# A change to a kernel

A Trainium2 kernel in raw Bass. Each change is traced through the code before it is run; then its result is given, and at the end why.

## The inputs

From the reference program:

~~~python
D_MODEL = 1024
BATCH = 1
SEQ = 512
DEPTH = 2
RET_HEADS = 4
RET_DK = 128
RET_DV = 128
RET_CHUNK = 128
ROPE_BASE = 10000.0
GDN_HEADS = 4
GDN_DK = 128
GDN_DV = 128
GDN_CHUNK = 64
SHORT_CONV = 4
RET_WIDTH = RET_HEADS * RET_DV
GDN_WIDTH = GDN_HEADS * GDN_DV
MIX0_OUT = RET_WIDTH + GDN_WIDTH
MIX0_SPLITS = (RET_HEADS * RET_DK, RET_HEADS * RET_DK, RET_WIDTH, RET_WIDTH,
               GDN_HEADS * GDN_DK, GDN_HEADS * GDN_DK, GDN_WIDTH, GDN_WIDTH,
               GDN_HEADS, GDN_HEADS)
MIX0_IN = sum(MIX0_SPLITS)
D_RNN = D_MODEL
LRU_BLOCKS = 8
LRU_BLOCK = D_RNN // LRU_BLOCKS
LRU_CONV = 4
LRU_C = 8.0
D_FF = ((8 * D_MODEL // 3 + 127) // 128) * 128
FFN_CONV = 3
EPS = 1e-6
N_EVEN = (DEPTH + 1) // 2
N_ODD = DEPTH // 2
HEAD_DIM = 64
SB_HEADS = 8
SWA_HEADS = 8
SWA_KV_HEADS = 2
WINDOW = 128
BLOCK = 128
D_FF_2 = 4 * D_MODEL
ROPE_THETA = 10000.0
NORM_EPS = 1e-6
N_BRANCHES = 2
SB_WIDTH = SB_HEADS * HEAD_DIM
SWA_Q_WIDTH = SWA_HEADS * HEAD_DIM
def setup_inputs(seed=0):
    out = dict(first_inputs(seed))
    for name, value in second_inputs(seed + 1).items():
        if name != "x":
            out[name + "_2"] = value
    return out
def setup_inputs(seed=0):
    import zlib
    import numpy as np
    out = dict(_drawn_inputs(seed))
    spreads = {}
    factors = {'gdn_out_gain': 4.845,
     'lru_b_a': 8.0,
     'lru_b_x': 8.0,
     'ffn_conv_b': 4.536,
     'mix_norm_g_2': 4.674,
     'q_norm_g_2': 8.0,
     'k_norm_g_2': 8.0,
     'sinks_2': 8.0}
    for name, (base, spread) in spreads.items():
        noise = np.random.default_rng([zlib.crc32(name.encode()), seed]).standard_normal(out[name].shape)
        drawn = base * np.exp(spread * noise) if base else spread * noise
        out[name] = __import__('jax').numpy.asarray(drawn.astype(out[name].dtype))
    for name, factor in factors.items():
        out[name] = (out[name] * factor).astype(out[name].dtype)
    return out
~~~

## The kernel

This version passes the check below. Parts that the changes do not touch are left out, as marked.

~~~python
import numpy as np
import concourse.bass as bass
import concourse.mybir as mybir
F32 = mybir.dt.float32
F32R = mybir.dt.float32r
BF16 = mybir.dt.bfloat16
ALU = mybir.AluOpType
ACT = mybir.ActivationFunctionType
AX = mybir.AxisListType
P = 128
T = 512
D = 1024
KT = D // P
TC = T // P
# ... lines 15 to 30 left out
PARTS = KT // 2
# ... lines 32 to 37 left out
    cols, at = {}, 0
# ... lines 39 to 56 left out
PAIRS = 4
def beside_pairs(layer):
    merges = [("merge", layer, m, gate) for m in range(KEPT_GATES) for gate in range(2)]
    units = [("pair", layer, 0, 3)] + [("pair", layer, 1, n) for n in (3, 0, 1, 2)]
    units += [("pair", layer, 2, n) for n in (0, 3, 1, 2)] + merges[:1]
    return units + [("pair", layer, 3, n) for n in (0, 3, 1, 2)] + merges[1:]
def unit_order():
    units = [("ba",)] + [("mix", hd, n) for hd in range(HEADS) for n in range(8)]
# ... lines 65 to 75 left out
    for layer in range(LAYERS2):
# ... lines 77 to 109 left out
    def mark(self, *event):
        self.n += 1
        self.plan[event] = self.n
        return self.sem, 1
    def at(self, *event):
        return self.sem, self.plan.get(event, 1)
    def now(self):
        return self.sem, self.n
# ... lines 118 to 120 left out
    def mark(self):
        return self.sem, 1
    def at(self, u):
        return self.sem, u + 1
class Arena:
    def __init__(self, nc, name, base):
        self.nc, self.name, self.at = nc, name, base
    def take(self, name, shape, dt=F32):
        size = int(np.prod(shape[1:])) * (2 if dt == BF16 else 4)
        t = self.nc.alloc_sbuf_tensor_at(f"{name}_{self.name}", shape, dt, offset=self.at)
        self.at += -(-size // 32) * 32
        return t
class Kernel:
    def __init__(self, nc, plans, wstream, w_vec, w_con, xT, out):
        self.nc = nc
        self.wstream, self.w_vec, self.w_con, self.xT, self.out = wstream, w_vec, w_con, xT, out
        self.pe_done = Done(nc.alloc_semaphore("pe_done"), plans.setdefault("pe", {}))
        self.act_done = Done(nc.alloc_semaphore("act_done"), plans.setdefault("act", {}))
# ... lines 139 to 162 left out
        self.y_hi = sbuf("y_hi", [P, KT, T], F32R)
# ... lines 164 to 171 left out
        self.rstd = sbuf("rstd", [P, T])
# ... lines 173 to 175 left out
        self.bank = [nc.alloc_psum_tensor(f"bank{b}", [P, T], F32) for b in range(8)]
        self.ident, self.ones, self.halves = (self.con[:, CON[n][0]:CON[n][0] + P] for n in ("ident", "ones", "halves"))
    def vcol(self, name, i=0, n=1):
        at = VEC[name] + i
        return self.vec[:, at:at + n]
    def const(self, name):
        at, w = CON[name]
        return self.w_con[:, at:at + w]
def mixer_memory(k):
    take = Arena(k.nc, "mix", k.base).take
# ... lines 186 to 196 left out
    k.mg, k.mrot, k.k_sq = [take(n, [P, T]) for n in ("g", "rot", "k_sq")]
# ... lines 198 to 208 left out
    take = Arena(k.nc, "lru", k.base).take
# ... lines 210 to 214 left out
def attention_memory(k):
    arena = Arena(k.nc, "att", k.base)
    take = arena.take
    k.kept, k.zeros = take("kept", [P, 2, T + 8]), take("zeros", [P, 8])
    k.id_b, k.mask_b = take("id_b", [P, P], BF16), take("mask_b", [P, 5 * P], BF16)
    k.cos64, k.sin64 = take("cos", [P, T]), take("sin", [P, T])
    k.both_gains = take("both_gains", [P, KT])
    k.gates = take("gates", [P, KEPT_GATES, 2, T])
    shared = arena.at
    k.ffn_mem[1] = ffn_memory(k, arena)
    k.ssum2, k.masks = take("ssum2", [P, T]), take("masks", [P, 4 * P])
# ... lines 226 to 232 stand in the diff
    k.wk = k.wq
    k.rot = Arena(k.nc, "att", k.ssum_at).take("rot", [P, T])
    k.wvt = take("wvt", [P, TC, P])
    k.p_t, k.pT = take("p_t", [P, 2, T]), take("pT", [P, 2, T])
    k.st, k.rq = take("st", [P, 5, 2, 2]), take("rq", [P, 2, TC, 2])
    arena.at = shared
    k.g_t = take("g_t", [P, 2, 2, T])
    k.m_hi, k.m_lo = take("m_hi", [P, KT, T], F32R), take("m_lo", [P, KT, T], F32R)
    k.ak, k.wk_t = take("ak", [P, T]), take("wk_t", [P, T])
    arena.at = shared
    k.rel = take("rel", [P, 2, T])
def memory(k):
    k.ffn_mem = {0: ffn_memory(k, Arena(k.nc, "ffn", k.base))}
    mixer_memory(k)
    lru_memory(k)
    attention_memory(k)
class Fill:
    def __init__(self, units, piece):
        self.units, self.piece, self.at = list(units), piece, 0
    def part(self, n=1):
        for _ in range(n):
            if self.at < PARTS * len(self.units):
                n_unit, at = divmod(self.at, PARTS)
                self.piece(n_unit, self.units[n_unit], at)
                self.at += 1
    def rest(self):
        self.part(PARTS * len(self.units) - self.at)
# ... lines 260 to 262 left out
def interleave(*tasks):
    order = sorted((first + (last - first) * (i + 1) / n, j)
                   for j, (_, n, first, last) in enumerate(tasks) for i in range(n))
    for _, j in order:
        next(tasks[j][0], None)
    for steps, *_ in tasks:
        assert next(steps, None) is None
ROWS = PAIRS * TC
STEP = 6
STICK_SLOTS = STEP * (ROWS + 1) + 1
PAIR_SLOTS = STEP * TC
PART_AT = (10, 22)
WINDOW_SLOTS = PAIR_SLOTS * (PAIRS - 1) + PART_AT[1] + 11
def filling(fill, parts):
    for _ in range(parts - 1):
# ... lines 278 to 286 stand in the diff
def ret_scores(k, j):
    b, at = ((2, 0), (3, 0), (5, 0), (5, 2 * P))[j]
# ... lines 289 to 294 stand in the diff
    return k.bank[2 + half][:, 0:seen_keys(i)]
def wq_sums(k):
# ... lines 297 to 305 stand in the diff
    return slice(half * 64, half * 64 + 64)
def by_tile(x):
    return x[:].rearrange("p (c i) -> p c i", c=TC)
def pe_program(k):
    pe, bank = k.nc.tensor, k.bank
    act_done, dve_done, unit_done, lo_done = k.act_done, k.dve_done, k.unit_done, k.lo_done
    mark = k.pe_done.mark
    emptied = {}
    def product(dst, slot, b, rh, rl, start, stop):
        wh = k.w_hi[:, slot, b * P:b * P + P]
        wl = k.w_lo[:, slot, b * P:b * P + P]
        pe.matmul(dst, wh, rh, start=start, stop=False)
        pe.matmul(dst, wh, rl, start=False, stop=False)
        return pe.matmul(dst, wl, rh, start=False, stop=stop)
    def blocks(u, b, ks, xh, xl, K, made=None):
        if ks[0] == 0:
            pe.wait_ge(*lo_done.at(u))
            if b in emptied:
                by, event = emptied[b]
                pe.wait_ge(*by.at(*event))
# ... lines 326 to 345 left out
    def wave_by_tile(names, xh, xl, event, made, lags, between=None):
        begun, rest = names[:len(lags)], names[len(lags):]
        for kk in range(KT):
            pe.wait_ge(*dve_done.at(*made(kk)))
            for name, lag in zip(begun, lags):
                if kk >= lag:
                    blocks(UNIT[name], BANK[name], [kk - lag], xh, xl, KT)
        if between:
            between()
        for name, lag in zip(begun, lags):
            if lag:
                blocks(UNIT[name], BANK[name], range(KT - lag, KT), xh, xl, KT)
# ... lines 358 to 360 left out
    def sum_squares(dst, src, stage):
        pe.wait_ge(*(k.pool_done if stage == ("ffn", 0) else dve_done).at("ssum", stage, KT - 1))
        pe.matmul(dst, k.ones, src[:], start=True, stop=True).then_inc(*mark("norm", stage))
# ... lines 364 to 378 left out
    def fill_piece(n, name, at):
        u = UNIT[name]
        blocks(u, BANK[name], range(2 * at, 2 * at + 2), k.x_hi, k.x_lo, KT)
        if at == PARTS - 1:
            emptied[BANK[name]] = (dve_done, ("fill", u))
    first = Fill([("mix", 0, n) for n in range(2, 8)], fill_piece)
    first.part(4)
    pe.wait_ge(*dve_done.at("ba"))
    for c in range(TC):
        mm = pe.transpose(ch(bank[3], c), ch(k.mrot, c), k.ident)
# ... lines 389 to 404 left out
    def mixer_head(hd, fill):
# ... lines 406 to 443 left out
        for lev in range(1, LEVELS):
# ... lines 445 to 449 left out
            for j in {5: (0, 1), 6: (2, 3)}.get(lev, ()):
                pe.wait_ge(*{0: dve_done.at("rope", hd), 1: dve_done.at("vb", hd), 2: dve_done.at("attn", hd),
# ... lines 452 to 470 left out
            if lev == 2:
# ... lines 472 to 474 left out
                mm.then_inc(*mark("v_t", hd))
# ... lines 476 to 482 left out
        for c in range(TC):
# ... lines 484 to 486 left out
            pe.matmul(bank[6][:, 0:P], ch(mk, c), k.state[:], start=True, stop=True).then_inc(*mark("ws", hd, c))
# ... lines 488 to 501 left out
            pe.matmul(bank[4][:, 0:P], ch(k.kt, c), k.vnew[:], start=True, stop=True).then_inc(*mark("kv", hd, c))
            pe.matmul(ch(bank[7], c), k.vnew[:], ch(k.dec, c), start=False, stop=True).then_inc(*mark("o", hd, c))
# ... lines 504 to 507 left out
    def mix_out_piece(n, name, at):
# ... lines 509 to 513 left out
        if third == 0:
            by, event = emptied[b]
            pe.wait_ge(*by.at(*event))
# ... lines 517 to 527 left out
    for hd in range(HEADS):
        if hd + 1 < HEADS:
            mixer_head(hd, Fill([("mix", hd + 1, n) for n in range(8)], fill_piece))
        else:
            mixer_head(hd, Fill([("mix_out", n) for n in range(6)], mix_out_piece))
    for b, by, event in ((2, act_done, ("o_root", HEADS - 1)), (3, act_done, ("ret_root", HEADS - 1)),
                         (4, dve_done, ("state", HEADS - 1, TC)), (5, act_done, ("wt", HEADS - 1)),
                         (6, dve_done, ("vnew", HEADS - 1, TC - 1)), (7, dve_done, ("o", HEADS - 1))):
        emptied[b] = (by, event)
    for i, kk in enumerate(LATE_Y):
        for m in range(KT):
# ... lines 539 to 543 left out
            if i == 0:
                by, event = emptied[b]
                pe.wait_ge(*by.at(*event))
            mm = product(bank[b][:], u % SPLIT, 2 * (m % 4) + i, k.y_hi[:, kk, :], k.y_lo[:, kk, :], i == 0, i == 1)
# ... lines 548 to 550 left out
    def conv_ffn(layer):
        stage = ("ffn", layer)
        for first, n in FF_GROUPS:
# ... lines 554 to 562 left out
            wave([("down", layer, first, m) for m in range(KT)], k.y_hi, k.y_lo, "added",
# ... lines 564 to 567 left out
    def lru_ax(half, four):
# ... lines 569 to 571 left out
        for n in range(4 * four, 4 * four + 4):
# ... lines 573 to 576 left out
            mm = product(bank[4 + n % 4][:], u % SPLIT, n, k.y_hi[:, m, :], k.y_lo[:, m, :], True, True)
# ... lines 578 to 597 left out
    wave_by_tile([("lru_out", m) for m in range(KT)], k.y_hi, k.y_lo, "added", lambda kk: ("lru_y", kk), (0, 0))
    conv_ffn(1)
    def final_sums():
        pe.wait_ge(*dve_done.at("ssum2", "final", KT - 1))
        pe.matmul(bank[7][:], k.ones, k.ssum[:], start=True, stop=True)
        pe.matmul(bank[6][:], k.ones, k.ssum2[:], start=True, stop=True).then_inc(*mark("norm", "final"))
    def stick(layer):
# ... lines 605 to 611 stand in the diff
        def logits(g):
            i = row_tile(g)
# ... lines 614 to 620 stand in the diff
            for half in range(2):
                pe.matmul(ch(z_view(k, half, i), i), k.id_b[:], k.mask_b[:, 0:P], start=False,
# ... lines 623 to 634 stand in the diff
            if g % TC == 0 and g > 0:
                pe.wait_ge(*dve_done.at("att_y", layer, g // TC - 1))
            pe.wait_ge(*act_done.at("stick_wT", layer, g, 1))
# ... lines 638 to 658 stand in the diff
            yield
            yield
    def window(layer):
        def sums(m):
            pe.wait_ge(*act_done.at("wq_sq", layer, m))
            if m > 0:
                pe.wait_ge(*act_done.at("pT", layer, m - 1, 0))
            for n in range(TC):
                mm = pe.matmul(wq_sums(k)[:, n, :], ch(k.sq, n), k.halves[:, 0:P:64], start=True, stop=True)
            mm.then_inc(*mark("wq_sum", layer, m))
        def scores(m, part):
# ... lines 670 to 673 left out
            if part == 1 and m + 1 < PAIRS:
# ... lines 675 to 681 left out
            for n in (2 * part, 2 * part + 1):
                before = max(n - 1, 0) * P
                to = (n % 2 + 1) * 2 * P
                for half in range(2):
                    r = head_rows(half)
                    mm = pe.matmul(bank[6 + half][:, to - (n + 1) * P + before:to], k.wq[r, n * P:n * P + P], k.wk_t[r, before:(n + 1) * P],
                                   start=False, stop=n % 2 == 1, skip_group_check=True)
            mm.then_inc(*mark("scores", layer, m, part))
        def turned(m, part):
            pe.wait_ge(*dve_done.at("probs", layer, m, part))
            for half in range(2):
                for j in range(4):
                    mm = pe.transpose(ch(bank[6 + half], j), ch(k.p_t[:, half], j), k.ident)
            mm.then_inc(*mark("pT", layer, m, part))
        def output(m, part):
# ... lines 697 to 699 left out
            for at, (key, first, last, to) in enumerate(blocks):
                for half in range(2):
                    r = slice(half * 64, half * 64 + 64)
                    mm = pe.matmul(bank[6][r, to:to + (last - first) * P], k.wvt[:, key, r],
# ... lines 704 to 706 left out
        for slot in window_slots():
            for m, at in slot:
                if at == norm_slot(m, SUMS_AT):
                    sums(m)
                for part in range(2):
                    if at == PART_AT[part]:
                        scores(m, part)
                    if at == PART_AT[part] + 6:
                        turned(m, part)
                    if at == PART_AT[part] + 9:
                        output(m, part)
            yield
    def attention(layer):
# ... lines 720 to 722 left out
        first = Fill([("pair", layer, 0, n) for n in range(3)], fill_piece)
# ... lines 724 to 726 left out
            pe.wait_ge(*act_done.at("scale", ("att", 1)))
        for c in range(TC):
            mm = pe.transpose(ch(bank[7], c), ch(k.wo, c), k.ident)
        mm.then_inc(*mark("wv_t", layer))
# ... lines 731 to 737 stand in the diff
            for gate in range(2 if m >= KEPT_GATES else 0):
                project(("merge", layer, m, gate), k.x_hi, k.x_lo, "gate")
            u = UNIT["merge", layer, m, 2]
# ... lines 741 to 747 stand in the diff
                             b % 4 == 0, b % 4 == 3)
            mm.then_inc(*unit_done.mark())
    for layer in range(LAYERS2):
# ... lines 751 to 755 left out
        for g in range(MLP_GROUPS):
# ... lines 757 to 763 left out
            wave([("mlp_down", layer, g, m) for m in range(KT)], k.y_hi, k.y_lo, "added",
                 lambda kk: ("mlp_y", layer, g, kk))
def act_program(k):
    act, bank, vcol = k.nc.scalar, k.bank, k.vcol
    pe_done, act_done, dve_done, unit_done = k.pe_done, k.act_done, k.dve_done, k.unit_done
    hi_done, mark, now = k.hi_done, act_done.mark, act_done.now
    def w_split():
# ... lines 771 to 776 left out
        act.activation(k.w_hi[:, u % SPLIT, :], k.raw[:, u % RAW, :], ACT.Copy).then_inc(*hi_done.mark())
# ... lines 778 to 782 left out
    def inverse_root(dst, src, scale, *event):
        act.activation(dst, src, ACT.Ln, scale=scale, bias=k.eps_col[:]).then_inc(*mark())
        act.wait_ge(*now())
        act.activation(dst, dst, ACT.Exp, scale=-0.5).then_inc(*mark(*event))
# ... lines 787 to 792 left out
    def next_x(stage, m, gain, both_gains=False):
        act.activation(k.x_hi[:, m, :], k.h[:, m, :], ACT.Copy, scale=gain).then_inc(*mark("x_hi", stage, m))
# ... lines 795 to 797 left out
        if both_gains:
            if m >= 2:
                act.wait_ge(*dve_done.at("ssum2", stage, m - 1))
            act.activation(k.rstd[:] if m > 0 else k.ssum2[:], k.h[:, m, :], ACT.Square,
                           scale=vcol("norm_final", m)).then_inc(*mark("h_sq2", stage, m))
    def down(units, stage=None, gain=None, gain_at=0, both_gains=False):
        for m, name in enumerate(units):
            act.wait_ge(*unit_done.at(UNIT[name]))
            w_split()
            if stage:
                act.wait_ge(*dve_done.at("added", UNIT[name]))
                next_x(stage, m, k.both_gains[:, m:m + 1] if both_gains else vcol(gain, gain_at + m), both_gains)
# ... lines 810 to 814 left out
    for m in range(KT):
# ... lines 816 to 818 left out
        next_x("mix", m, vcol("norm_mix", m))
# ... lines 820 to 825 left out
    def fill_piece(n, name, at):
        if at == PARTS - 1:
            w_split()
    def taps(hd, j):
        dst, w0 = (k.mq, k.mk, k.mv)[j][hd % 2], hd * 4 + j * 16
# ... lines 831 to 835 left out
        act.activation(dst[:], k.mpad[j][:, 3:], ACT.Copy, scale=vcol("gdn_conv", w0 + 3)).then_inc(*mark())
        for s in range(3):
            act.activation(k.taps[s], k.mpad[j][:, s:s + T], ACT.Copy,
                           scale=vcol("gdn_conv", w0 + s)).then_inc(*mark("taps", hd, j))
# ... lines 840 to 855 left out
    act.activation(k.neg_a[:], vcol("a_log", 0, HEADS), ACT.Exp).then_inc(*mark("neg_a"))
# ... lines 857 to 871 left out
    def norm_root(hd, which):
        dst, b = (k.k_sq[:], 7) if which == "k" else (k.q_sq, 5 if hd > 0 else 3)
        act.wait_ge(*pe_done.at(which + "_sum", hd))
        inverse_root(dst, bank[b][:], 1.0, which + "_root", hd)
    for which in "kqv":
# ... lines 877 to 879 left out
    for which in "kq":
        norm_root(0, which)
    first.rest()
    def mixer_head(hd, fill):
# ... lines 884 to 886 left out
        at = CON["ret_decay"][0] + hd * T
# ... lines 888 to 896 left out
        act.activation(k.vt_r[:], by_tile(bank[2]), ACT.Copy).then_inc(*mark("vr_t", hd))
        fill.part(share[1])
        fill.part(share[2])
        for lev in range(1, LEVELS):
            act.wait_ge(*pe_done.at("xs", hd, lev))
            act.activation(k.xs[:], bank[4][:], ACT.Copy).then_inc(*mark("xs", hd, lev))
# ... lines 903 to 913 left out
        act.activation(k.mv[hd % 2][:], bank[4][:], ACT.Copy).then_inc(*mark("us", hd))
        act.activation(k.mk[hd % 2][:], bank[5][:], ACT.Copy).then_inc(*mark("wt", hd))
        for c in range(TC):
            fill.part()
            if c == 0:
# ... lines 919 to 922 left out
                act.activation(k.mrot[:], bank[2][:], ACT.Copy).then_inc(*mark("ret", hd))
# ... lines 924 to 932 left out
        act.activation(k.y_hi[:, hd, :], k.mrot[:], ACT.Copy).then_inc(*mark("mix_y", hd))
        act.wait_ge(*dve_done.at("o", hd))
        act.activation(k.y_hi[:, hd + HEADS, :], k.mv[hd % 2][:], ACT.Copy).then_inc(*mark("mix_y", hd + HEADS))
# ... lines 936 to 945 left out
    def conv_ffn(layer, next_stage, next_gain, next_at):
        norm(("ffn", layer))
        pad, cv = k.ffn_mem[layer]
        for first, n in FF_GROUPS:
            for i in range(first, first + n):
                for j in range(2):
# ... lines 952 to 957 left out
                    act.activation(cv[j][:], pad[j][:, 2:], ACT.Identity, scale=vcol("ffn_conv", m * 3 + layer * 132 + 2),
                                   bias=vcol("ffn_conv_b", m + layer * 44)).then_inc(*mark("tap", layer, i, j))
# ... lines 960 to 963 left out
                act.activation(k.y_hi[:, i - first, :], cv[1][:], ACT.Copy).then_inc(*mark("ffn_y", layer, i))
# ... lines 965 to 968 left out
    act.activation(k.c8[:, 0, :], vcol("lru_lambda", 0, LRU_TILES), ACT.Abs).then_inc(*mark())
# ... lines 970 to 976 left out
    def lru_tap(m):
        act.wait_ge(*dve_done.at("pad", UNIT["lru_x", m]))
        act.activation(k.xr[:, m, :], k.lpad[m % 2][:, 3:], ACT.Identity, scale=vcol("lru_conv", m * 4 + 3),
                       bias=vcol("lru_conv_b", m)).then_inc(*mark("lru_tap", m))
    def lru_x_hi(m):
        act.wait_ge(*dve_done.at("lru_conv", m))
        act.activation(k.y_hi[:, m, :], k.xr[:, m, :], ACT.Copy).then_inc(*mark("lru_xr", m))
# ... lines 984 to 1024 left out
    def lru_y(m):
        act.wait_ge(*dve_done.at("lru_out", m))
        act.activation(k.y_hi[:, m, :], k.xr[:, m, :], ACT.Copy).then_inc(*mark("lru_y", m))
# ... lines 1028 to 1079 left out
    for dst, name in ((k.masks[:, 0:P], "sb_mask"), (k.masks[:, P:4 * P], "swa_mask"), (k.cos64[:], "cos64"), (k.sin64[:], "sin64")):
        act.dma_start(dst, k.const(name)).then_inc(k.att_loaded, 16)
# ... lines 1082 to 1084 left out
    act.wait_ge(*pe_done.at("norm", "final"))
    inverse_root(k.rstd[:], bank[7][:], 1.0 / D, "rstd", "final")
    act.wait_ge(*dve_done.at("scale_sq"))
    inverse_root(k.scale[:], k.scale[:], 1.0 / D, "scale", "final")
# ... lines 1089 to 1103 stand in the diff
                    seen = seen_keys(row_tile(g - 1))
# ... lines 1105 to 1115 stand in the diff
                    act.wait_ge(*pe_done.at("z", layer, g, half))
                    if g >= 1:
                        act.wait_ge(*pe_done.at("stick_wT", layer, g - 1, half))
                    z = z_view(k, half, row_tile(g))
                    act.activation(k.keep[:, half, 0:seen], z, ACT.Sigmoid, scale=-1.0).then_inc(*mark())
                    act.activation(k.stick_w[:, half, 0:seen], z,
                                   ACT.Sigmoid).then_inc(*mark("stick_keep", layer, g, half))
            yield
            yield
    def window(layer):
        def squares(m):
            act.wait_ge(*dve_done.at("fill", UNIT["pair", layer, m, 3]))
            act.activation(k.sq, k.lands[3][:], ACT.Square).then_inc(*mark("wq_sq", layer, m))
        def exps(m, part):
            act.wait_ge(*dve_done.at("max", layer, m, part))
            for half in range(2):
                for n in range(2):
                    act.activation(k.p_t[:, half, n * 2 * P:n * 2 * P + 2 * P], bank[6 + half][:, n * 2 * P:n * 2 * P + 2 * P],
                                   ACT.Exp, scale=k.rq[:, m % 2, 2 * part + n, half:half + 1],
                                   bias=k.st[:, 1, half, n:n + 1], accum_out=k.st[:, 2, half, n:n + 1]).then_inc(*mark())
            act.activation(k.st[:, 3], k.st[:, 0], ACT.Exp).then_inc(*mark("exps", layer, m, part))
        def mean(m):
            act.wait_ge(*pe_done.at("wq_sum", layer, m))
            act.activation(k.rq[:, m % 2], wq_sums(k), ACT.Copy, scale=1.0 / 64).then_inc(*mark("wq_mean", layer, m))
        def root(m):
            act.wait_ge(*act_done.at("wq_mean", layer, m))
            inverse_root(k.rq[:, m % 2], k.rq[:, m % 2], 1.0, "wq_root", layer, m)
        for slot in window_slots():
            for m, at in slot:
                if at == norm_slot(m, SQUARES_AT):
                    squares(m)
                if at == norm_slot(m, SUMS_AT):
                    mean(m)
                for part in range(2):
                    if at == PART_AT[part] + 1:
                        ln_exp_tables()
                        if m == 0 and part == 0:
                            root(0)
                        if part == 1 and m + 1 < PAIRS:
                            root(m + 1)
                        exps(m, part)
                        sigmoid_tables()
                    if at == PART_AT[part] + 6:
                        act.wait_ge(*pe_done.at("pT", layer, m, part))
                        for half in range(2):
                            act.activation(k.pT[:, half, :], bank[6 + half][:], ACT.Copy).then_inc(*mark("pT", layer, m, part))
                    if at == PART_AT[part] + 9:
                        act.wait_ge(*pe_done.at("wo", layer, m, part))
                        act.activation(part_of(k.y_hi, m, part), bank[6][:, 0:2 * P],
                                       ACT.Copy).then_inc(*mark("part_y", layer, m, part))
            yield
    def attention(layer):
# ... lines 1168 to 1170 left out
        first = Fill([("pair", layer, 0, n) for n in range(3)], fill_piece)
        act.wait_ge(*dve_done.at("fill", UNIT["kv", layer, 1]))
        act.activation(k.sq, k.wk[:], ACT.Square).then_inc(*mark("wk_sq", layer))
        act.wait_ge(*pe_done.at("wv_t", layer))
        act.activation(k.wvt[:], by_tile(bank[7]), ACT.Copy).then_inc(*mark("wvt", layer))
        first.part(4)
        act.wait_ge(*pe_done.at("wk_sum", layer))
        if layer == 0:
# ... lines 1179 to 1185 stand in the diff
            g = k.gates[:, m] if m < KEPT_GATES else k.g_t[:, j]
            for gate in range(2):
                u = UNIT["merge", layer, m, gate]
                if m >= KEPT_GATES:
# ... lines 1190 to 1196 left out
            act.activation(k.m_hi[:, m, :], g[:, 0, :], ACT.Copy).then_inc(*mark("merged_hi", layer, m))
    for layer in range(LAYERS2):
# ... lines 1199 to 1202 left out
        for g in range(MLP_GROUPS):
            for i in range(KT):
# ... lines 1205 to 1210 left out
                act.activation(k.y_hi[:, i, :], k.rel[:, j, :], ACT.Copy).then_inc(*mark("mlp_y", layer, g, i))
# ... lines 1212 to 1220 left out
def dve_program(k):
    dve, bank, vcol = k.nc.vector, k.bank, k.vcol
    pe_done, act_done, dve_done, unit_done = k.pe_done, k.act_done, k.dve_done, k.unit_done
    mark, now = dve_done.mark, dve_done.now
    def w_low():
        u = k.next_lo
        if u >= N_UNITS:
            return
        dve.wait_ge(*k.hi_done.at(u))
        dve.tensor_tensor(k.w_lo[:, u % SPLIT, :], k.raw[:, u % RAW, :], k.w_hi[:, u % SPLIT, :].bitcast(F32),
                          ALU.subtract).then_inc(*k.lo_done.mark())
        k.next_lo += 1
    def next_x(stage, m, gain, both_gains=False):
# ... lines 1234 to 1241 left out
        if m > 0 and both_gains:
            dve.wait_ge(*act_done.at("h_sq2", stage, m))
            dve.tensor_tensor(k.ssum2[:], k.ssum2[:], k.rstd[:], ALU.add).then_inc(*mark("ssum2", stage, m))
    def norm(stage):
        dve.wait_ge(*act_done.at("scale", stage))
    def scaled(dst, src, *event):
        return dve.tensor_tensor(dst, src, k.scale[:], ALU.mult).then_inc(*mark(*event))
    def down(units, stage=None, gain=None, gain_at=0, both_gains=False):
        for m, name in enumerate(units):
# ... lines 1251 to 1253 left out
            w_low()
            if stage:
                next_x(stage, m, k.both_gains[:, m:m + 1] if both_gains else vcol(gain, gain_at + m), both_gains)
    dve.memset(k.eps_col[:], EPS).then_inc(*mark("eps"))
    dve.wait_ge(k.gain_loaded, 16)
    for m in range(KT):
        if m in FIRST_SPLITS:
            w_low()
        dve.wait_ge(k.x_loaded[m], 16)
        next_x("mix", m, vcol("norm_mix", m))
    dve.wait_ge(k.vec_loaded, 16)
    w_low()
    w_low()
# ... lines 1267 to 1269 left out
    def fill_piece(n, name, at):
# ... lines 1271 to 1331 left out
    def rope(x, rot, hd):
        dve.wait_ge(*now())
        dve.tensor_tensor(rot[0:64, :], x[64:128, :], k.sin128[64:128, :], ALU.mult).then_inc(*mark())
        dve.wait_ge(*now())
        dve.tensor_tensor(rot[64:128, :], x[0:64, :], k.sin128[0:64, :], ALU.mult).then_inc(*mark())
        dve.wait_ge(*now())
        dve.tensor_tensor(x[:], x[:], k.cos128[:], ALU.mult).then_inc(*mark())
        dve.wait_ge(*now())
        dve.tensor_tensor(x[:], x[:], rot[:], ALU.add).then_inc(*mark("rope", hd))
    def mixer_head(hd, fill):
# ... lines 1342 to 1344 left out
        big_u, um, inv, invT, rot = k.decb, k.um, k.inv, k.invT, k.mrot
# ... lines 1346 to 1354 left out
        dve.tensor_tensor(by_tile(k.dec), by_tile(k.dec), every_tile(k.tri_le[:, None, :]), ALU.mult).then_inc(*mark())
# ... lines 1356 to 1358 left out
        dve.tensor_tensor(by_tile(um), by_tile(big_u), every_tile(k.levels[:, 0:1, :]), ALU.mult).then_inc(*mark("um", hd, 0))
# ... lines 1360 to 1367 left out
        for lev in range(1, LEVELS):
# ... lines 1369 to 1390 left out
            if lev == 4:
                dve.wait_ge(*pe_done.at("v_t", hd))
# ... lines 1393 to 1397 left out
        for c in range(TC):
            dve.wait_ge(*act_done.at("us", hd))
            dve.wait_ge(*pe_done.at("ws", hd, c))
            dve.tensor_tensor(k.vnew[:], ch(us, c), bank[6][:, 0:P], ALU.subtract).then_inc(*mark("vnew", hd, c))
# ... lines 1402 to 1408 left out
            if c == 2:
                dve.wait_ge(*act_done.at("ret_root", hd))
                dve.tensor_tensor(rot[:], rot[:], k.rstd[:], ALU.mult).then_inc(*mark("ret_scaled", hd))
            if c == 3:
                dve.wait_ge(*dve_done.at("ret_scaled", hd))
                dve.tensor_tensor(rot[:], rot[:], g_r[:], ALU.mult).then_inc(*mark("ret", hd))
# ... lines 1415 to 1420 left out
        dve.scalar_tensor_tensor(us[:], bank[7][:], vcol("gdn_gain"), k.rstd[:], ALU.mult, ALU.mult).then_inc(*mark())
# ... lines 1422 to 1430 left out
    def mix_out_piece(n, name, at):
        m, third = divmod(n * PARTS + at, 3)
        if third == 2:
            dve.wait_ge(*(unit_done.at(UNIT[name]) if at == PARTS - 1 else pe_done.at("mix_begun", m)))
# ... lines 1435 to 1482 left out
    for j, name in enumerate(("lru_b_a", "lru_b_x")):
        dve.tensor_scalar(k.half_b[:, j, :], vcol(name, 0, LRU_TILES), 0.5, None, ALU.mult).then_inc(*mark())
    dve.tensor_scalar(k.c8[:, 1, :], vcol("lru_lambda", 0, LRU_TILES), -1.0, 0.0, ALU.mult, ALU.max).then_inc(*mark())
# ... lines 1486 to 1554 left out
    w_low()
# ... lines 1556 to 1578 left out
    dve.tensor_tensor(k.both_gains[:], vcol("norm_final", 0, KT), vcol("mix_norm2", 0, KT), ALU.mult).then_inc(*mark("both_gains"))
# ... lines 1580 to 1583 left out
    dve.tensor_copy(k.id_b[:], k.ident).then_inc(*mark())
# ... lines 1585 to 1587 left out
    dve.wait_ge(*act_done.at("rstd", "final"))
    dve.tensor_tensor(k.scale[:], k.rstd[:], k.rstd[:], ALU.mult).then_inc(*mark())
# ... lines 1590 to 1592 left out
    dve.tensor_tensor(k.scale[:], k.scale[:], k.rstd[:], ALU.mult).then_inc(*mark("scale_final"))
    dve.wait_ge(*now())
    def h_final(kks):
        for kk in kks:
            dve.scalar_tensor_tensor(k.h[:, kk, :], k.h[:, kk, :], vcol("norm_final", kk), k.rstd[:], ALU.mult,
                                     ALU.mult).then_inc(*mark("h_final"))
    def queries_and_keys(layer, pair):
        at = (layer, pair)
        dve.wait_ge(*dve_done.at("fill", UNIT["pair", layer, pair, 1]))
        dve.tensor_copy(k.aq[:], k.lands[0][:]).then_inc(*mark())
        dve.tensor_copy(k.ak[:], k.lands[1][:]).then_inc(*mark("qk", *at))
    def stick(layer):
        def scan(g, half):
            seen = seen_keys(row_tile(g))
            dve.wait_ge(*act_done.at("stick_keep", layer, g, half))
            if g > 0:
                dve.wait_ge(*k.pool_done.at("stick_w", layer, g - 1, half))
            dve.tensor_tensor_scan(k.kept[:, half, T - seen:T][:, ::-1], k.keep[:, half, 0:seen][:, ::-1],
                                   k.zeros[:, 0:1].to_broadcast([P, seen]), 1.0, ALU.mult,
                                   ALU.add).then_inc(*mark("kept", layer, g, half))
        for g in range(ROWS + 2):
            if 1 <= g <= ROWS:
                scan(g - 1, 1)
            if g % TC == 0 and 0 < g < ROWS:
                queries_and_keys(layer, g // TC)
            yield
            if g > 1 and (g - 1) % TC == 0:
                pair = (g - 1) // TC - 1
                dve.wait_ge(*act_done.at("att_y", layer, pair))
                dve.tensor_tensor(k.y_lo[:, pair, :], bank[5][:], k.y_hi[:, pair, :].bitcast(F32),
                                  ALU.subtract).then_inc(*mark("att_y", layer, pair))
            yield
            yield
            yield
            yield
            if g < ROWS:
                scan(g, 0)
            yield
# ... lines 1631 to 1660 stand in the diff
            return k.vec[:, at:at + 5:4].rearrange("p (h o) -> p h o", o=1).to_broadcast([P, 2, 2])
        def offsets(m, part):
            rq = k.rq[:, m % 2, 2 * part:2 * part + 2, :].rearrange("p n h -> p h n")
            dve.wait_ge(*now())
# ... lines 1665 to 1669 left out
        def probabilities(m, part):
            dve.wait_ge(*act_done.at("exps", layer, m, part))
            dve.tensor_tensor(k.st[:, 4], k.st[:, 2], k.st[:, 3], ALU.add).then_inc(*mark())
            dve.wait_ge(*now())
            dve.reciprocal(k.st[:, 4], k.st[:, 4]).then_inc(*mark())
            dve.wait_ge(*now())
            for half in range(2):
# ... lines 1677 to 1686 stand in the diff
                        dve.wait_ge(*pe_done.at("scores", layer, m, part))
                        for half in range(2):
                            dve.tensor_reduce(k.st[:, 0, half], bank[6 + half][:].rearrange("p (n s) -> p n s", n=2), AX.X,
# ... lines 1690 to 1693 left out
                    if at == PART_AT[part] + 3:
                        probabilities(m, part)
                    if at == PART_AT[part] + 10:
                        dve.wait_ge(*act_done.at("part_y", layer, m, part))
                        mm = dve.tensor_tensor(part_of(k.y_lo, m, part), bank[6][:, 0:2 * P],
# ... lines 1699 to 1707 stand in the diff
            if name[0] == "merge":
                dst, factor = k.gates[:, name[2], name[3], :], 1.0
            elif name[0] == "kv":
                dst, factor = (k.wk, k.wo)[name[2]], 1.0
            else:
# ... lines 1713 to 1730 stand in the diff
            g = k.gates[:, m] if m < KEPT_GATES else k.g_t[:, j]
            for gate in range(2 if m >= KEPT_GATES else 0):
                u = UNIT["merge", layer, m, gate]
                dve.wait_ge(*unit_done.at(u))
                scaled(g[:, gate, :], bank[BANK["merge", layer, m, gate]][:], "gate", u)
                w_low()
# ... lines 1737 to 1742 left out
            w_low()
# ... lines 1744 to 1746 left out
    for layer in range(LAYERS2):
# ... lines 1748 to 1751 left out
        for g in range(MLP_GROUPS):
            for i in range(KT):
# ... lines 1754 to 1757 left out
                w_low()
                dve.wait_ge(*act_done.at("mlp_y", layer, g, i))
                dve.tensor_tensor(k.y_lo[:, i, :], k.rel[:, j, :], k.y_hi[:, i, :].bitcast(F32),
# ... lines 1761 to 1766 left out
def sp_program(k):
# ... lines 1768 to 1781 left out
    for dst, name in ((k.tri_le, "tri_le"), (k.cos128, "cos128"), (k.sin128, "sin128"), (k.levels, "levels")):
        sp.dma_start(dst[:], k.const(name)).then_inc(k.mix_loaded, 16)
# ... lines 1784 to 1786 left out
def pool_program(k):
    pool, pe_done, dve_done, mark, now = k.nc.gpsimd, k.pe_done, k.dve_done, k.pool_done.mark, k.pool_done.now
    def conv(hd, j, sums=range(3)):
        dst = (k.mq, k.mk, k.mv)[j][hd % 2]
        pool.wait_ge(*k.act_done.at("taps", hd, j))
        for s in sums:
            pool.wait_ge(*now())
            pool.tensor_tensor(dst[:], dst[:], k.taps[s], ALU.add).then_inc(*mark("conv", hd, j))
    def mask(hd, lev):
# ... lines 1796 to 1798 left out
        pool.tensor_tensor(by_tile(k.um), by_tile(k.decb), k.levels[:, lev:lev + 1, :].to_broadcast([P, TC, P]),
# ... lines 1800 to 1820 left out
    for layer in range(LAYERS2):
        for g in range(ROWS):
            seen = seen_keys(row_tile(g))
            for half in range(2):
                w = k.stick_w[:, half, 0:seen]
                pool.wait_ge(*dve_done.at("kept", layer, g, half))
                pool.tensor_tensor(w, w, k.kept[:, half, T - seen + 1:T + 1],
                                   ALU.mult).then_inc(*mark("stick_w", layer, g, half))
# ... lines 1829 to 1846 left out
    units = {}
# ... lines 1848 to 1857 left out
    for layer in range(2):
# ... lines 1859 to 1868 left out
    for half in range(2):
# ... lines 1870 to 1874 left out
    for layer in range(LAYERS2):
# ... lines 1876 to 1896 left out
    units = unit_arrays(a)
    return np.stack([units[name] for name in ORDER])
def pack_vectors(a):
# ... lines 1900 to 1908 left out
    parts = [("norm_mix", cols(a["norm_mix"])), ("norm_ffn", cols(a["norm_ffn"])),
# ... lines 1910 to 1958 left out
def kernel(**inputs):
# ... lines 1960 to 1963 left out
    args = [nc.dram_tensor(name, x.shape, F32, kind="ExternalInput").ap() for name, x in arrays.items()]
    args.append(nc.dram_tensor("outT", (P, KT, T), F32, kind="ExternalOutput").ap())
# ... lines 1966 to 1968 left out
~~~

## The check

Each version is built for the chip and then run in the instruction-level simulator with its race detector on. The run must end, and the outputs must be finite and agree with the reference within bounds. A version can fail by a data race, a semaphore race, a deadlock, NaN or inf, wrong values, a read of memory that it has not written, or a refusal by the build. The simulator fills memory that was never written with NaN and refuses most reads of bytes that still belong to an earlier tile.

## Change 1, to the kernel above

~~~diff
--- before.py
+++ after.py
@@ -226,7 +226,7 @@
     arena.at = shared
     k.lands = [take(n, [P, T]) for n in ("land_q", "land_k", "land_v", "land_w")]
     k.aq = take("q", [P, T])
-    k.vt = take("vt", [P, TC, P])
+    k.vt = take("vt", [P, 2, TC, P])
     k.stick_w, k.keep = take("stick_w", [P, 2, T]), take("keep", [P, 2, T])
     k.stick_wT = take("stick_wT", [P, 2, T])
     k.wq, k.wo = [take(n, [P, T]) for n in ("wq", "wo")]
@@ -278,9 +278,13 @@
         fill.part()
         yield
     fill.part()
-def layer_tasks(stick, window, fill):
-    return ((stick, STICK_SLOTS, 0, STICK_SLOTS / WINDOW_SLOTS), (window, WINDOW_SLOTS, 0, 1),
-            (filling(fill, len(fill.units) * PARTS), len(fill.units) * PARTS, 0, 1))
+SPLIT_LAG, EVICT_LAG, LOW_LAG = 1, 1, 4
+def layer_tasks(stick, window, *fills):
+    tasks = [(stick, STICK_SLOTS, 0, STICK_SLOTS / WINDOW_SLOTS), (window, WINDOW_SLOTS, 0, 1)]
+    for fill, lag in fills:
+        parts = len(fill.units) * PARTS
+        tasks.append((filling(fill, parts), parts, lag / parts, (parts + lag) / parts))
+    return tasks
 def window_slots():
     for t in range(WINDOW_SLOTS):
         yield [(m, t - PAIR_SLOTS * m) for m in range(PAIRS)]
@@ -289,6 +293,8 @@
     return k.bank[b][:, at:at + T - j * P]
 def seen_keys(i):
     return (i + 1) * P
+def turned_bank(k, half):
+    return k.bank[4 - half]
 def row_tile(g):
     return TC - 1 - g % TC
 def z_view(k, half, i):
@@ -297,9 +303,9 @@
     return k.bank[7][:, 0:2 * TC].rearrange("p (n h) -> p n h", n=TC)
 def part_of(y, m, part):
     return y[:, m + 4, part * 2 * P:part * 2 * P + 2 * P]
-SQUARES_AT, SUMS_AT = 16, 19
+SQUARES_AT, SUMS_AT = 16, 18
 def norm_slot(m, at):
-    return at - 12 if m == 0 else at - PAIR_SLOTS
+    return at - 10 if m == 0 else at - PAIR_SLOTS
 def ch(x, c):
     return x[:, c * P:c * P + P]
 def head_rows(half):
@@ -605,7 +611,7 @@
         def values(pair):
             pe.wait_ge(*dve_done.at("fill", UNIT["pair", layer, pair, 2]))
             if pair > 0:
-                pe.wait_ge(*act_done.at("stick_wT", layer, pair * TC - 1, 1))
+                pe.wait_ge(*act_done.at("stick_wT", layer, pair * TC - 1, 0))
             for c in range(TC):
                 mm = pe.transpose(ch(bank[4], c), ch(k.lands[2], c), k.ident)
             mm.then_inc(*mark("v_t", layer, pair))
@@ -614,7 +620,7 @@
             if g % TC == 0:
                 pe.wait_ge(*dve_done.at("qk", layer, g // TC))
             if g > 0:
-                pe.wait_ge(*act_done.at("stick_keep", layer, g - 1, 1))
+                pe.wait_ge(*act_done.at("stick_wT", layer, g - 1, 1))
             for half in range(2):
                 r = head_rows(half)
                 pe.matmul(z_view(k, half, i), k.aq[r, i * P:i * P + P], k.ak[r, 0:seen_keys(i)], start=True, stop=False)
@@ -623,12 +629,10 @@
                           stop=True).then_inc(*mark("z", layer, g, half))
         def turned(g, half):
             pe.wait_ge(*k.pool_done.at("stick_w", layer, g, half))
-            if half == 1:
-                pe.wait_ge(*act_done.at("stick_wT", layer, g, 0))
-            else:
-                pe.wait_ge(*(act_done.at("stick_wT", layer, g - 1, 1) if g % TC else act_done.at("vt", layer, g // TC)))
+            if half == 0:
+                pe.wait_ge(*(act_done.at("stick_wT", layer, g - 1, 0) if g % TC else act_done.at("vt", layer, g // TC)))
             for s in range(row_tile(g) + 1):
-                mm = pe.transpose(ch(bank[4], s), ch(k.stick_w[:, half], s), k.ident)
+                mm = pe.transpose(ch(turned_bank(k, half), s), ch(k.stick_w[:, half], s), k.ident)
             mm.then_inc(*mark("stick_wT", layer, g, half))
         def output(g):
             i = row_tile(g)
@@ -638,21 +642,21 @@
             for s in range(i + 1):
                 for half in range(2):
                     r = slice(half * 64, half * 64 + 64)
-                    mm = pe.matmul(bank[5][r, i * P:i * P + P], k.vt[:, s, r], ch(k.stick_wT[:, half], s), start=s == 0,
+                    mm = pe.matmul(bank[5][r, i * P:i * P + P], k.vt[:, g // TC % 2, s, r], ch(k.stick_wT[:, half], s), start=s == 0,
                                    stop=s == i)
             mm.then_inc(*mark("att_o", layer, g))
         for g in range(ROWS + 2):
             if g >= 2:
                 output(g - 2)
-            if (g - 1) % TC == 0 and g - 1 < ROWS:
-                values((g - 1) // TC)
             yield
             if 1 <= g <= ROWS:
                 turned(g - 1, 0)
             yield
-            yield
             if 1 <= g <= ROWS:
                 turned(g - 1, 1)
+            yield
+            if g % TC == 0 and g < ROWS:
+                values(g // TC)
             yield
             if g < ROWS:
                 logits(g)
@@ -731,7 +735,7 @@
         pe.wait_ge(*act_done.at("wk_sq", layer))
         pe.matmul(bank[6][:], k.halves, k.sq, start=True, stop=True).then_inc(*mark("wk_sum", layer))
         first.rest()
-        interleave(*layer_tasks(stick(layer), window(layer), Fill(beside_pairs(layer), fill_piece)))
+        interleave(*layer_tasks(stick(layer), window(layer), (Fill(beside_pairs(layer), fill_piece), 0)))
     def merge(layer):
         for m in range(KT):
             j = m % 2
@@ -741,7 +745,7 @@
             pe.wait_ge(*lo_done.at(u))
             if m >= 2:
                 pe.wait_ge(*dve_done.at("merged", layer, m - 2))
-            for b in range(KT):
+            for b in (0, 1, 2, 4, 5, 6, 3, 7):
                 if m == 0:
                     pe.wait_ge(*(dve_done.at("att_y", layer, b) if b < 4 else dve_done.at("part_y", layer, b - 4, 1)))
                 mm = product(bank[2 + 2 * j + b // 4][:], u % SPLIT, b, k.y_hi[:, b, :], k.y_lo[:, b, :],
@@ -1089,15 +1093,10 @@
     def stick(layer):
         sigmoid_tables()
         for g in range(ROWS + 2):
-            if g >= 1 and (g - 1) % TC == 0:
-                pair = (g - 1) // TC
-                if pair > 0:
-                    act.wait_ge(*pe_done.at("att_o", layer, g - 2))
-                if pair < PAIRS:
-                    act.wait_ge(*pe_done.at("v_t", layer, pair))
-                    act.activation(k.vt[:], by_tile(bank[4]), ACT.Copy).then_inc(*mark("vt", layer, pair))
-                if pair > 0:
-                    act.activation(k.y_hi[:, pair - 1, :], bank[5][:], ACT.Copy).then_inc(*mark("att_y", layer, pair - 1))
+            if g > 1 and (g - 1) % TC == 0:
+                pair = (g - 1) // TC - 1
+                act.wait_ge(*pe_done.at("att_o", layer, g - 2))
+                act.activation(k.y_hi[:, pair, :], bank[5][:], ACT.Copy).then_inc(*mark("att_y", layer, pair))
             yield
             for half in range(2):
                 if 1 <= g <= ROWS:
@@ -1105,11 +1104,14 @@
                     act.wait_ge(*pe_done.at("stick_wT", layer, g - 1, half))
                     if g >= 2:
                         act.wait_ge(*pe_done.at("att_o", layer, g - 2))
-                    act.activation(k.stick_wT[:, half, 0:seen], bank[4][:, 0:seen],
+                    act.activation(k.stick_wT[:, half, 0:seen], turned_bank(k, half)[:, 0:seen],
                                    ACT.Copy).then_inc(*mark("stick_wT", layer, g - 1, half))
                 yield
-                if half == 0:
-                    yield
+            if g % TC == 0 and g < ROWS:
+                pair = g // TC
+                act.wait_ge(*pe_done.at("v_t", layer, pair))
+                act.activation(k.vt[:, pair % 2], by_tile(bank[4]), ACT.Copy).then_inc(*mark("vt", layer, pair))
+            yield
             for half in range(2):
                 if g < ROWS:
                     seen = seen_keys(row_tile(g))
@@ -1179,7 +1181,7 @@
             act.wait_ge(*dve_done.at("h_final"))
         inverse_root(k.rstd[:], bank[6][:], 1.0 / 64, "wk_root", layer)
         first.rest()
-        interleave(*layer_tasks(stick(layer), window(layer), Fill(beside_pairs(layer), fill_piece)))
+        interleave(*layer_tasks(stick(layer), window(layer), (Fill(beside_pairs(layer), fill_piece), SPLIT_LAG)))
     def merge(layer):
         for m in range(KT):
             j = m % 2
@@ -1631,30 +1633,30 @@
     def rope(dst, rot, *event):
         for a in range(0, P, 64):
             lo, hi = slice(a, a + 32), slice(a + 32, a + 64)
-            dve.wait_ge(*now())
-            dve.tensor_tensor(rot[lo, :], dst[hi, :], k.sin64[hi, :], ALU.mult).then_inc(*mark())
-            dve.wait_ge(*now())
-            dve.tensor_tensor(rot[hi, :], dst[lo, :], k.sin64[lo, :], ALU.mult).then_inc(*mark())
-            yield
+            for to, by in ((lo, hi), (hi, lo)):
+                dve.wait_ge(*now())
+                dve.tensor_tensor(rot[to, :], dst[by, :], k.sin64[by, :], ALU.mult).then_inc(*mark())
+                yield
         dve.wait_ge(*now())
         dve.tensor_tensor(dst[:], dst[:], k.cos64[:], ALU.mult).then_inc(*mark())
+        yield
         dve.wait_ge(*now())
         dve.tensor_tensor(dst[:], dst[:], rot[:], ALU.add).then_inc(*mark(*event))
         yield
+    def keys(layer):
+        dve.wait_ge(*act_done.at("wk_root", layer))
+        dve.wait_ge(*now())
+        dve.scalar_tensor_tensor(k.wk[:], k.wk[:], vcol("k_gain2", layer), k.rstd[:], ALU.mult,
+                                 ALU.mult).then_inc(*mark())
+        for _ in rope(k.wk, k.rot):
+            pass
+        dve.wait_ge(*now())
+        dve.tensor_scalar(k.wk_t[:], k.wk[:], 0.125, None, ALU.mult).then_inc(*mark("wk", layer))
     def window(layer):
-        def keys():
-            dve.wait_ge(*act_done.at("wk_root", layer))
-            dve.wait_ge(*now())
-            dve.scalar_tensor_tensor(k.wk[:], k.wk[:], vcol("k_gain2", layer), k.rstd[:], ALU.mult,
-                                     ALU.mult).then_inc(*mark())
-            yield
-            yield from rope(k.wk, k.rot)
-            dve.wait_ge(*now())
-            dve.tensor_scalar(k.wk_t[:], k.wk[:], 0.125, None, ALU.mult).then_inc(*mark("wk", layer))
-            yield
         def queries(m):
             dve.wait_ge(*now())
             dve.tensor_scalar(k.wq[:], k.lands[3][:], vcol("q_gain2", layer), None, ALU.mult).then_inc(*mark())
+            yield
             yield from rope(k.wq, k.rot, "wq", layer, m)
         def sinks(m):
             at = VEC["sinks2"] + layer * 8 + m
@@ -1677,10 +1679,10 @@
                 for n in range(2):
                     p = k.p_t[:, half, n * 2 * P:n * 2 * P + 2 * P]
                     dve.tensor_scalar(p, p, k.st[:, 4, half, n:n + 1], None, ALU.mult).then_inc(*mark("probs", layer, m, part))
-        turning = keys()
+        turning = iter(())
         for slot in window_slots():
             for m, at in slot:
-                if at == PART_AT[0] - 4:
+                if at == (6 if m == 0 else 1):
                     turning = queries(m)
                 for part in range(2):
                     if at == PART_AT[part] + 1:
@@ -1699,9 +1701,17 @@
                                                part_of(k.y_hi, m, part).bitcast(F32), ALU.subtract)
                         mm.then_inc(*mark("part_y", layer, m, part))
             next(turning, None)
+            if slot[1][1] < 0:
+                next(turning, None)
             yield
     def attention(layer):
+        def low_piece(n, name, at):
+            if at == PARTS - 1:
+                w_low()
         def fill_piece(n, name, at):
+            evicted(n, name, at)
+            low_piece(n, name, at)
+        def evicted(n, name, at):
             if at < PARTS - 1:
                 return
             u = UNIT[name]
@@ -1713,18 +1723,21 @@
                 dst, factor = k.lands[name[3]], 0.125 if name[3] == 0 else 1.0
                 if name[2] > 0 and name[3] == 2:
                     dve.wait_ge(*pe_done.at("v_t", layer, name[2] - 1))
+                if name[2] > 0 and name[3] == 3:
+                    dve.wait_ge(*act_done.at("wq_sq", layer, name[2] - 1))
             dve.wait_ge(*unit_done.at(u))
             dve.scalar_tensor_tensor(dst if name[0] == "merge" else dst[:], bank[BANK[name]][:], factor, k.scale[:], ALU.mult,
                                      ALU.mult).then_inc(*mark("fill", u))
-            w_low()
         first = Fill([("kv", layer, n) for n in range(2)] + [("pair", layer, 0, n) for n in range(3)], fill_piece)
         first.part(8)
         if layer == 0:
             h_final(range(KT))
         first.part(8)
         queries_and_keys(layer, 0)
+        keys(layer)
         first.rest()
-        interleave(*layer_tasks(stick(layer), window(layer), Fill(beside_pairs(layer), fill_piece)))
+        interleave(*layer_tasks(stick(layer), window(layer), (Fill(beside_pairs(layer), evicted), EVICT_LAG),
+                                (Fill(beside_pairs(layer), low_piece), LOW_LAG)))
     def merge(layer):
         for m in range(KT):
             j = m % 2
~~~

### Trace

1. Hunks in order.
   - `attention_memory`: `vt` becomes `[P, 2, TC, P]`; every later tensor of that overlay moves.
   - `layer_tasks`: takes (fill, lag) pairs; constants 1, 1, 4.
   - `turned_bank`: half 0 to bank 4, half 1 to bank 3.
   - `SUMS_AT` 19 to 18; the m = 0 offset goes from 12 to 10.
   - PE `values`, `logits`, `turned`, `output`: new waits, `vt` indexed by `g // TC % 2`, `values` moved to g % TC == 0.
   - PE fill lag 0; `merge` product order changed.
   - ACT `stick`: `att_y` and `vt` copies separated; `stick_wT` read from the new banks; ACT fill lag 1.
   - DVE: `rope` yields more often; `keys` runs before the interleave; `queries` starts earlier; eviction and `w_low` separated; new wait on `wq_sq`.

2. Bytes of the first overlay. It can be added from `shared`, per partition.
   - `lands`: 4 x 2048 = 8192. `q`: 10240.
   - `vt`: 4096 now, to 14336 (was 2048, to 12288).
   - `stick_w`, `keep`: 22528. `stick_wT`: 26624. `wq`, `wo`: 30720.
   - `rot` uses its own arena at `ssum_at`. `wvt`: 32768. `p_t`: 36864. `pT`: 40960.
   - `st` `[P, 5, 2, 2]`: 80 bytes, rounded to 96, at 40960 to 41056. `rq` `[P, 2, TC, 2]`: 64 bytes, 41056 to 41120.

3. Bytes of the second overlay, which restarts with `arena.at = shared`. `g_t` takes 8192, `m_hi` 16384 to 24576, `m_lo` 16384 to 40960 (F32R counts 4 bytes in `Arena.take`). Then `k.ak, k.wk_t = take("ak", [P, T]), take("wk_t", [P, T])`: `ak` is 40960 to 43008, `wk_t` follows.
   Before the change the first overlay put `st` at 38912 and `rq` at 39008, ending at 39072, below `ak` and inside `m_lo`, which merging writes later. Now `st` covers bytes 0 to 80 of `ak` and `rq` bytes 96 to 160, that is `ak` columns 0 to 19 and 24 to 39, on all partitions. `alloc_sbuf_tensor_at` takes explicit offsets and the passing kernel already overlays tensors, so the overlap alone need not stop the build.

4. Are `ak` and `rq` live together? `queries_and_keys(layer, 0)` writes `ak` before the interleave, and `logits(0)` to `logits(3)` read `k.ak[r, 0:seen_keys(i)]`. In the same interleave ACT's `mean(m)` runs `act.activation(k.rq[:, m % 2], wq_sums(k), ACT.Copy, scale=1.0 / 64)`. Both are live.

5. Is the first overwrite ordered with the reads? Stick and window call number s both sit at time s/105, with stick first on ties.
   - ACT `mean(0)`: `norm_slot(0, 18)` = 8, call 9. It writes the first half of `rq`, `ak` columns 24 to 31.
   - PE `logits(1)`: g = 1 occupies calls 7 to 12, `logits` is its fifth segment, call 11. `row_tile(1)` = 2, so it reads columns 0 to 383.
   - `logits(1)` waits `act_done.at("stick_wT", layer, 0, 1)`. ACT issues that in the third segment of g = 1, call 9, ahead of window call 9, so that value comes before `mean(0)`.
   - `mean(0)` waits `pe_done.at("wq_sum", layer, 0)`, marked on PE call 9, earlier than `logits(1)`. It does not wait for `logits(1)`.
   - `scores(0, 0)` is PE window call 11, after stick call 11, so any wait in its left-out lines comes too late for `logits(1)`. A fill wait for bank or weights concerns units at or before this time; could it carry one past `mean(0)`? ACT `hi_done` is a separate semaphore, incremented by `w_split`, and may chain through `w_low`. The position of those increments depends on left-out counts.
   
6. The last question of step 5 needs another pair that a chained wait cannot rescue. DVE's `tensor_reduce` into `k.st[:, 0, half]` at window call 12 waits for `scores(0, 0)`, and ACT's exponentials write `st` after it. PE `logits(2)` at call 17 reads columns 0 to 255 and waits only for `stick_wT(1, 1)`, ACT call 15. Part 0 `probabilities(0, 0)` run on DVE at window call 14 and write `st` 4, columns 16 to 19. The chain to `logits(2)` runs `kept(1, 1)`, DVE first segment of g = 2, call 13, then Pool, `turned`, `stick_wT(1, 1)`. DVE call 13 precedes call 14, so that chain does not cover these writes. Part 1 writes at calls 24 to 26 meet `logits(4)`, PE call 29, in the same way.
   Whichever way the fill waits fall, the bytes of `ak` are replaced by means and softmax statistics between reads of the same pair's keys, and DVE's `queries_and_keys(layer, 1)` at call 25 writes over `st` and `rq` in turn. ACT also reads `rq` as the `scale` of its exponentials while DVE writes `ak` there. That DVE write follows no wait protecting the part 1 statistics: `exps(0, 1)` is ACT window call 24, and DVE waits for it in `probabilities(0, 1)` at window call 26, after call 25. `scan(3, 1)` waits `stick_keep(3, 1)`, ACT call 24 or earlier on the stick side, ahead of `exps(0, 1)`.
   This is a second unordered pair, ACT reading `rq` and writing `st` against DVE writing `ak`. `h` and the outputs then depend on it as well.

7. Banks. Does half 1 transposing into bank 3 collide with `z`? `turned(g, 1)` waits Pool's `stick_w(g, 1)`, which follows `kept(g, 1)` and ACT's `stick_keep(g, 1)`, the last read of that `z`. `logits(g + 1)` waits `stick_wT(g, 1)`. Closed both ways. Bank 4: `values` waits `stick_wT(4 * pair - 1, 0)`, and `turned(g, 0)` at g % TC == 0 waits `vt`. Closed.

8. `vt` double buffer. Pair p + 1 fills the other half while `output(4p + 2)` and `output(4p + 3)` still read pair p. The same half returns two pairs later, after `att_o` waits on ACT. Closed.

9. `queries`: seven segments. m = 0 starts in slot 6 at two per slot, ending in slot 9, before `scores` in slot 10. Later m start at slot 1 and end at 7. `wq` is rewritten at slot 25, after DVE waited `scores(0, 1)` in slot 23. `lands[3]` gets the `wq_sq` wait. `KEPT_GATES` is left out, so the exact fill slots stay open.

10. `merge` order: start and stop tests `b % 4 == 0` and `b % 4 == 3` still hold for 0, 1, 2, 4, 5, 6, 3, 7. Bank 2 or 4 takes 0, 1, 2, 3, the other 4, 5, 6, 7, each in order. Closed.

11. Weighing. The deciding fault is the 2 KiB growth of `vt`, which pushes `st` and `rq` onto the live keys `ak`. Its accesses sit on PE, ACT and DVE with no wait between them, so the race detector should report it before the wrong values reach the comparison. The rest closes or rests on unseen constants. The forecast is a data race in SBUF, with wrong values as the nearest alternative.

Verdict before the run: it fails with a data race (chance of passing: 4 in 100).

### Result

The version failed with a data race.

~~~text
RaceCondition: Single-core race (core 0)
WRITE(rq_att_155) without proper synchronization with prior op READ(ak_att_159) which is PE instruction #5526, but this WRITE is only synchronized with PE instructions through #5519.
Prior Instruction I-7706 :  PE Matmult wait:S[act_done]>=543 out=[dt.float32@bank2_set:[[512, 128], [1, 384]]] in=[dt.float32@ak_att_159_set:[[512, 64], [1, 384]], dt.float32@q_att_143_set+256:[[512, 64], [1, 128]]] start_tensor_calc=True stop_tensor_calc=False tile_size=(64, 128) tile_position=(0, 0) 
Current Instruction I-16585 : ACT Activation wait:S[pe_done]>=225 out=[dt.float32@rq_att_155_set:[[16, 128], [1, 8]]] in=[dt.float32@bank7_set:[[512, 128], [1, 8]], 0, 0.015625, 0] func=ActivationFunctionType.Copy  update:S[act_done]++1
~~~

## Trying a fix

Steps 2 to 5 found this fault: the WRITE of `rq_att_155` is ACT's `mean(0)`, scale 0.015625, and the READ of `ak_att_159`, 384 columns, is PE's `logits(1)`. The larger `vt` is sound; `ak` and `wk_t` need bytes after `rq`, outside the first overlay.

~~~diff
--- before.py
+++ after.py
@@ -236,8 +236,8 @@
     k.p_t, k.pT = take("p_t", [P, 2, T]), take("pT", [P, 2, T])
     k.st, k.rq = take("st", [P, 5, 2, 2]), take("rq", [P, 2, TC, 2])
+    k.ak, k.wk_t = take("ak", [P, T]), take("wk_t", [P, T])
     arena.at = shared
     k.g_t = take("g_t", [P, 2, 2, T])
     k.m_hi, k.m_lo = take("m_hi", [P, KT, T], F32R), take("m_lo", [P, KT, T], F32R)
-    k.ak, k.wk_t = take("ak", [P, T]), take("wk_t", [P, T])
     arena.at = shared
     k.rel = take("rel", [P, 2, T])
~~~

Taken right after `rq`, `ak` covers 41120 to 43168 and `wk_t` ends at 45216, while `m_lo` still ends at 40960, so these tensors share no bytes. The arena ends 160 bytes higher than before, which likely fits. The larger risk is a second fault in the moved waits or lags: `KEPT_GATES` fixes when DVE fills land before its own waits. A pass is more likely than not. Chance of passing: 72 in 100.

The patched version passed the check.

The run confirms that the race on `ak` is gone and that no second fault shows in the check; the patched version was not run on a chip. The patch cures the fault: it moves two tensors and adds no wait, so the doubled `vt` and every moved wait stay. The end of `wk_t` moves up by 160 bytes, which the build accepted; whether the arena's highest byte moves rests on the left-out size of `ffn_memory`. The try is wrong in "outside the first overlay": the patch takes both tensors at the end of that overlay, past the end of `m_lo`. No hunk was tested alone.

## Why change 1 failed

The rule is that tensors with different names may share bytes only if those bytes do not hold live values of both at the same time, and if each access of one to them is ordered before the next write of the other. Order alone is not enough, since a read that is ordered after the other tensor's write still finds the wrong bytes. It comes from the explicit offsets of `alloc_sbuf_tensor_at` and the restarts at `shared`. Before the change `rq` ended at 39072, below `ak`, inside `m_lo`, which merging writes later.

A chip would be harmed: `logits(2)` waits for a later `stick_wT` on ACT and so reads keys that `mean(0)` has replaced. The Trainium skill's overview calls unsynchronised access to one memory by independent engines a real hazard.

The trace in hindsight. Steps 2, 3 and 5 decided it; their byte counts and call numbers hold, and step 5 names the pair that the message reports. Step 6 is false in "Part 1 writes at calls 24 to 26 meet `logits(4)`": the DVE reduction at call 24 precedes the `qk` copy at 25 that `logits(4)` awaits, and ACT's `exps(0, 1)` at call 24 precedes `stick_wT` at 27. Of these only the `probabilities` writes at call 26 can be unordered, and whether they are rests on the left-out `KEPT_GATES`: `values(1)`, ahead of `logits(4)` on PE, waits for a DVE fill whose slot that constant sets. Step 6 also says step 5 "needs another pair", whereas the message fits step 5's pair, settling the doubt about left-out fill waits. The other pairs of step 6, which the message does not name, vanish in the patched version. Step 11 is too broad in "with no wait between them": some of these accesses are ordered, as `logits(2)` is after `mean(0)`. Step 8 is false in saying that `output(4p + 2)` still reads pair p while the other half is filled: PE issues it in the first segment of g = 4p + 4, ahead of `values(p + 1)`, whose `v_t` the ACT `vt` copy awaits, so only `output(4p + 3)` can overlap that copy; its "Closed" still holds. Step 9 left the fill slots open; the first message does not settle them, and the patched version passed with them unchanged.

To carry over. When a tensor grows inside one of several overlays that restart at the same offset, add up both layouts in bytes and check that tensors newly sharing bytes are not live together and that their accesses are ordered; here the growth left statistics buffers pushed onto keys still being read.
